# Reordering of the GpSimd tail of the attention block: row stores and scaled-sum updates for the last three token tiles, with a new hand-off from the Vector engine

A Trainium2 kernel in raw Bass, reviewed for correctness before it was run.

## The reference

~~~python
import math
import jax
import jax.numpy as jnp
from jax import lax
import numpy as np
D_MODEL = 1024
BATCH = 1
SEQ = 128
DEPTH = 1
DEC_BATCH = 1
DEC_SEQ = 512
PAST_LEN = 128
GRID_W = 64
HEAD_DIM = 64
NA_HEADS = D_MODEL // (2 * HEAD_DIM)
DIFF_HEADS = D_MODEL // (4 * HEAD_DIM)
NA_WIDTH = NA_HEADS * HEAD_DIM
DIFF_WIDTH = DIFF_HEADS * 2 * HEAD_DIM
MIX_WIDTH = NA_WIDTH + DIFF_WIDTH
QKV_WIDTH = 3 * NA_WIDTH + 3 * DIFF_WIDTH
NA_WIN_H = 8
NA_WIN_W = 16
N_EXPERTS = 16
EC_CAPACITY_FACTOR = 2
D_FF = int(math.ceil(8 * D_MODEL / 3 / 128)) * 128
ROPE_THETA = 10000.0
Q_BLOCK = 128
NORM_EPS = 1e-5
NEG_INF = -1e30
DEEPNORM_ALPHA = (2.0 * DEPTH) ** 0.25
DEEPNORM_BETA = (8.0 * DEPTH) ** -0.25
kernel_name = "hybrid_na_diffattn_ec_moe_dit_step"
def _layer_norm(x, g, b):
    xf = x.astype(jnp.float32)
    mu = jnp.mean(xf, axis=-1, keepdims=True)
    var = jnp.mean(jnp.square(xf - mu), axis=-1, keepdims=True)
    return ((xf - mu) * lax.rsqrt(var + NORM_EPS)).astype(x.dtype) * g + b
def _rms_norm(x, g):
    xf = x.astype(jnp.float32)
    return (xf * lax.rsqrt(jnp.mean(xf * xf, axis=-1, keepdims=True) + NORM_EPS)).astype(x.dtype) * g
def _modulation(cvec, w_ada, b_ada):
    m = jax.nn.silu(cvec) @ w_ada + b_ada
    return jnp.split(m[..., None, :], 6, axis=-1)
def _axial_rope(n_tokens):
    t = jnp.arange(n_tokens)
    row = (t // GRID_W).astype(jnp.float32)
    col = (t % GRID_W).astype(jnp.float32)
    half = HEAD_DIM // 2
    inv = ROPE_THETA ** (-jnp.arange(0, half, 2, dtype=jnp.float32) / half)
    ang_r = row[:, None] * inv[None, :]
    ang_c = col[:, None] * inv[None, :]
    ang = jnp.concatenate([ang_r, ang_r, ang_c, ang_c], axis=-1)
    return jnp.cos(ang), jnp.sin(ang)
def _rot_half(x):
    x1, x2 = jnp.split(x, 2, axis=-1)
    return jnp.concatenate([-x2, x1], axis=-1)
def _apply_rope(x, cos, sin):
    xr, xc = jnp.split(x, 2, axis=-1)
    rot = jnp.concatenate([_rot_half(xr), _rot_half(xc)], axis=-1)
    return x * cos.astype(x.dtype) + rot * sin.astype(x.dtype)
def _project(h, w_in):
    b, s, _ = h.shape
    qkv = h @ w_in
    cuts = [NA_WIDTH, 2 * NA_WIDTH, 3 * NA_WIDTH,
            3 * NA_WIDTH + DIFF_WIDTH, 3 * NA_WIDTH + 2 * DIFF_WIDTH]
    na_q, na_k, na_v, df_q, df_k, df_v = jnp.split(qkv, cuts, axis=-1)
    def na_heads(t):
        return t.reshape(b, s, NA_HEADS, HEAD_DIM).transpose(0, 2, 1, 3)
    def diff_qk(t):
        return t.reshape(b, s, DIFF_HEADS, 2, HEAD_DIM).transpose(0, 2, 3, 1, 4)
    df_v = df_v.reshape(b, s, DIFF_HEADS, 2 * HEAD_DIM).transpose(0, 2, 1, 3)
    return na_heads(na_q), na_heads(na_k), na_heads(na_v), diff_qk(df_q), diff_qk(df_k), df_v
def _dense_attention(q, k, v):
    b, h, sq, d = q.shape
    nblk = sq // Q_BLOCK
    qb = q.reshape(b, h, nblk, Q_BLOCK, d).transpose(2, 0, 1, 3, 4)
    def block(qblk):
        s = jnp.einsum("bhqd,bhkd->bhqk", qblk, k, preferred_element_type=jnp.float32) * (d ** -0.5)
        p = jax.nn.softmax(s, axis=-1).astype(v.dtype)
        return jnp.einsum("bhqk,bhkd->bhqd", p, v)
    o = lax.map(block, qb)
    return o.transpose(1, 2, 0, 3, 4).reshape(b, h, sq, d)
def _diff_attention(q, k, v, lam):
    b, h, _, sq, d = q.shape
    nblk = sq // Q_BLOCK
    qb = q.reshape(b, h, 2, nblk, Q_BLOCK, d).transpose(3, 0, 1, 2, 4, 5)
    def block(qblk):
        s = jnp.einsum("bhmqd,bhmkd->bhmqk", qblk, k, preferred_element_type=jnp.float32) * (d ** -0.5)
        p = jax.nn.softmax(s, axis=-1)
        a = (p[:, :, 0] - lam * p[:, :, 1]).astype(v.dtype)
        return jnp.einsum("bhqk,bhke->bhqe", a, v)
    o = lax.map(block, qb)
    return o.transpose(1, 2, 0, 3, 4).reshape(b, h, sq, 2 * d)
def _neighbourhood_attention(q, k, v, k_ctx, v_ctx, rpb):
    b, h, s, d = q.shape
    rows = s // GRID_W
    kh = min(NA_WIN_H, rows)
    kw = NA_WIN_W
    r = jnp.arange(rows)
    w = jnp.arange(GRID_W)
    r0 = jnp.clip(r - kh // 2, 0, rows - kh)
    band_rows = r0[:, None] + jnp.arange(kh)[None, :]
    c0 = jnp.clip(w - kw // 2, 0, GRID_W - kw)
    in_win = (w[None, :] >= c0[:, None]) & (w[None, :] < c0[:, None] + kw)
    row_off = band_rows - r[:, None] + (NA_WIN_H - 1)
    col_off = jnp.clip(w[None, :] - w[:, None], -(kw - 1), kw - 1) + (NA_WIN_W - 1)
    bias = rpb[:, row_off[:, None, :, None], col_off[None, :, None, :]]
    qg = q.reshape(b, h, rows, GRID_W, d)
    kg = k.reshape(b, h, rows, GRID_W, d)[:, :, band_rows]
    vg = v.reshape(b, h, rows, GRID_W, d)[:, :, band_rows]
    scale = d ** -0.5
    s_loc = jnp.einsum("bhrwd,bhrijd->bhrwij", qg, kg, preferred_element_type=jnp.float32) * scale
    s_loc = s_loc + bias[None].astype(jnp.float32)
    s_loc = jnp.where(in_win[None, None, None, :, None, :], s_loc, NEG_INF)
    s_ctx = jnp.einsum("bhrwd,bhld->bhrwl", qg, k_ctx, preferred_element_type=jnp.float32) * scale
    n_loc = kh * GRID_W
    s_all = jnp.concatenate([s_loc.reshape(b, h, rows, GRID_W, n_loc), s_ctx], axis=-1)
    p = jax.nn.softmax(s_all, axis=-1).astype(v.dtype)
    p_loc = p[..., :n_loc].reshape(b, h, rows, GRID_W, kh, GRID_W)
    p_ctx = p[..., n_loc:]
    o = (jnp.einsum("bhrwij,bhrijd->bhrwd", p_loc, vg)
         + jnp.einsum("bhrwl,bhld->bhrwd", p_ctx, v_ctx))
    return o.reshape(b, h, s, d)
def _merge_heads(na_o, df_o, subln_g, lambda_init, w_out):
    b, _, s, _ = na_o.shape
    df_o = _rms_norm(df_o, subln_g) * (1.0 - lambda_init)
    o = jnp.concatenate([na_o.transpose(0, 2, 1, 3).reshape(b, s, NA_WIDTH),
                         df_o.transpose(0, 2, 1, 3).reshape(b, s, DIFF_WIDTH)], axis=-1)
    return o @ w_out
def _context_attention(h, w_in, w_out, lam, lambda_init, subln_g):
    na_q, na_k, na_v, df_q, df_k, df_v = _project(h, w_in)
    na_o = _dense_attention(na_q, na_k, na_v)
    df_o = _diff_attention(df_q, df_k, df_v, lam)
    out = _merge_heads(na_o, df_o, subln_g, lambda_init, w_out)
    return out, na_k, na_v, df_k, df_v
def _latent_attention(h, ck_na, cv_na, ck_df, cv_df, w_in, w_out, rpb, lam, lambda_init, subln_g):
    s = h.shape[1]
    na_q, na_k, na_v, df_q, df_k, df_v = _project(h, w_in)
    cos, sin = _axial_rope(s)
    df_q = _apply_rope(df_q, cos, sin)
    df_k = _apply_rope(df_k, cos, sin)
    na_o = _neighbourhood_attention(na_q, na_k, na_v, ck_na, cv_na, rpb)
    df_o = _diff_attention(df_q,
                           jnp.concatenate([ck_df, df_k], axis=3),
                           jnp.concatenate([cv_df, df_v], axis=2), lam)
    return _merge_heads(na_o, df_o, subln_g, lambda_init, w_out)
def _expert_choice_ffn(h, w_router, w_gate, w_up, w_down):
    b, n, d = h.shape
    cap = EC_CAPACITY_FACTOR * n // N_EXPERTS
    aff = jax.nn.softmax(jnp.einsum("bnd,de->bne", h, w_router,
                                    preferred_element_type=jnp.float32), axis=-1)
    g, idx = lax.top_k(jnp.swapaxes(aff, 1, 2), cap)
    xs = jax.vmap(lambda hb, ib: hb[ib])(h, idx)
    a = jnp.einsum("becd,edf->becf", xs, w_gate)
    u = jnp.einsum("becd,edf->becf", xs, w_up)
    y = jnp.einsum("becf,efd->becd", jax.nn.silu(a) * u, w_down) * g[..., None].astype(h.dtype)
    return jax.vmap(lambda yb, ib: jnp.zeros((n, d), h.dtype).at[ib.reshape(-1)].add(yb.reshape(-1, d)))(y, idx)
def setup_inputs(seed: int = 0) -> dict:
    key = jax.random.key(seed)
    ks = jax.random.split(key, 26)
    f32 = jnp.float32
    nrm = lambda k, shape: jax.random.normal(k, shape, f32)
    nrel_h, nrel_w = 2 * NA_WIN_H - 1, 2 * NA_WIN_W - 1
    return {
        "x_prompt": nrm(ks[0], (BATCH, SEQ, D_MODEL)),
        "x_sample": nrm(ks[1], (DEC_BATCH, DEC_SEQ, D_MODEL)),
        "cache_na_k": nrm(ks[2], (DEC_BATCH, DEPTH, NA_HEADS, PAST_LEN, HEAD_DIM)),
        "cache_na_v": nrm(ks[3], (DEC_BATCH, DEPTH, NA_HEADS, PAST_LEN, HEAD_DIM)),
        "cache_diff_k": nrm(ks[4], (DEC_BATCH, DEPTH, DIFF_HEADS, 2, PAST_LEN, HEAD_DIM)),
        "cache_diff_v": nrm(ks[5], (DEC_BATCH, DEPTH, DIFF_HEADS, PAST_LEN, 2 * HEAD_DIM)),
        "c": nrm(ks[6], (DEC_BATCH, D_MODEL)),
        "c_ctx": nrm(ks[7], (D_MODEL,)),
        "w_ada": nrm(ks[8], (DEPTH, D_MODEL, 6 * D_MODEL)) * (0.5 * D_MODEL ** -0.5),
        "b_ada": nrm(ks[9], (DEPTH, 6 * D_MODEL)) * 0.01,
        "w_in": nrm(ks[10], (DEPTH, D_MODEL, QKV_WIDTH)) * D_MODEL ** -0.5,
        "w_out": nrm(ks[11], (DEPTH, MIX_WIDTH, D_MODEL)) * (MIX_WIDTH ** -0.5 * DEEPNORM_BETA),
        "na_rel_bias": nrm(ks[12], (DEPTH, NA_HEADS, nrel_h, nrel_w)) * 0.1,
        "lambda_q1": nrm(ks[13], (DEPTH, HEAD_DIM)) * 0.1,
        "lambda_k1": nrm(ks[14], (DEPTH, HEAD_DIM)) * 0.1,
        "lambda_q2": nrm(ks[15], (DEPTH, HEAD_DIM)) * 0.1,
        "lambda_k2": nrm(ks[16], (DEPTH, HEAD_DIM)) * 0.1,
        "subln_g": 1.0 + 0.01 * nrm(ks[17], (DEPTH, 2 * HEAD_DIM)),
        "ln1_g": 1.0 + 0.01 * nrm(ks[18], (DEPTH, D_MODEL)),
        "ln1_b": 0.01 * nrm(ks[19], (DEPTH, D_MODEL)),
        "ln2_g": 1.0 + 0.01 * nrm(ks[20], (DEPTH, D_MODEL)),
        "ln2_b": 0.01 * nrm(ks[21], (DEPTH, D_MODEL)),
        "w_router": nrm(ks[22], (DEPTH, D_MODEL, N_EXPERTS)) * D_MODEL ** -0.5,
        "w_gate": nrm(ks[23], (DEPTH, N_EXPERTS, D_MODEL, D_FF)) * D_MODEL ** -0.5,
        "w_up": nrm(ks[24], (DEPTH, N_EXPERTS, D_MODEL, D_FF)) * D_MODEL ** -0.5,
        "w_down": nrm(ks[25], (DEPTH, N_EXPERTS, D_FF, D_MODEL)) * (D_FF ** -0.5 * DEEPNORM_BETA),
    }
def reference(x_prompt, x_sample, cache_na_k, cache_na_v, cache_diff_k, cache_diff_v, c, c_ctx,
              w_ada, b_ada, w_in, w_out, na_rel_bias, lambda_q1, lambda_k1, lambda_q2, lambda_k2,
              subln_g, ln1_g, ln1_b, ln2_g, ln2_b, w_router, w_gate, w_up, w_down):
    xp = x_prompt
    xs = x_sample
    na_k_list, na_v_list, df_k_list, df_v_list = [], [], [], []
    for l in range(DEPTH):
        lambda_init = 0.8 - 0.6 * math.exp(-0.3 * l)
        lam = (jnp.exp(jnp.sum((lambda_q1[l] * lambda_k1[l]).astype(jnp.float32)))
               - jnp.exp(jnp.sum((lambda_q2[l] * lambda_k2[l]).astype(jnp.float32)))
               + lambda_init)
        sh1, sc1, g1, sh2, sc2, g2 = _modulation(c_ctx, w_ada[l], b_ada[l])
        a, nk, nv, dk, dv = _context_attention(xp * (1.0 + sc1) + sh1, w_in[l], w_out[l],
                                               lam, lambda_init, subln_g[l])
        xp = _layer_norm(DEEPNORM_ALPHA * xp + g1 * a, ln1_g[l], ln1_b[l])
        f = _expert_choice_ffn(xp * (1.0 + sc2) + sh2, w_router[l], w_gate[l], w_up[l], w_down[l])
        xp = _layer_norm(DEEPNORM_ALPHA * xp + g2 * f, ln2_g[l], ln2_b[l])
        na_k_list.append(nk)
        na_v_list.append(nv)
        df_k_list.append(dk)
        df_v_list.append(dv)
        sh1, sc1, g1, sh2, sc2, g2 = _modulation(c, w_ada[l], b_ada[l])
        a = _latent_attention(xs * (1.0 + sc1) + sh1, cache_na_k[:, l], cache_na_v[:, l],
                              cache_diff_k[:, l], cache_diff_v[:, l], w_in[l], w_out[l],
                              na_rel_bias[l], lam, lambda_init, subln_g[l])
        xs = _layer_norm(DEEPNORM_ALPHA * xs + g1 * a, ln1_g[l], ln1_b[l])
        f = _expert_choice_ffn(xs * (1.0 + sc2) + sh2, w_router[l], w_gate[l], w_up[l], w_down[l])
        xs = _layer_norm(DEEPNORM_ALPHA * xs + g2 * f, ln2_g[l], ln2_b[l])
    new_na_k = jnp.stack(na_k_list, axis=1)
    new_na_v = jnp.stack(na_v_list, axis=1)
    new_diff_k = jnp.stack(df_k_list, axis=1)
    new_diff_v = jnp.stack(df_v_list, axis=1)
    return (xp, xs, new_na_k, new_na_v, new_diff_k, new_diff_v)
_drawn_inputs = setup_inputs
def setup_inputs(seed=0):
    import zlib
    import numpy as np
    out = dict(_drawn_inputs(seed))
    spreads = {}
    factors = {'cache_na_k': 8.0,
     'cache_na_v': 7.101,
     'cache_diff_k': 5.381,
     'cache_diff_v': 4.487,
     'b_ada': 4.227,
     'na_rel_bias': 64.0,
     'lambda_q1': 8.0,
     'lambda_k1': 200.0,
     'lambda_q2': 8.0,
     'lambda_k2': 8.0,
     'subln_g': 192.188,
     'ln1_g': 5.6,
     'ln1_b': 17.691,
     'ln2_g': 188.074,
     'ln2_b': 187.682}
    for name, (base, spread) in spreads.items():
        noise = np.random.default_rng([zlib.crc32(name.encode()), seed]).standard_normal(out[name].shape)
        drawn = base * np.exp(spread * noise) if base else spread * noise
        out[name] = jnp.asarray(drawn.astype(out[name].dtype))
    for name, factor in factors.items():
        out[name] = (out[name] * factor).astype(out[name].dtype)
    return out
~~~

## The kernel before

This version passed the check below.

Parts that the change does not touch are left out, as marked.

~~~python
import math
from contextlib import ExitStack
import numpy as np
import concourse.bass as bass
from concourse import mybir
from concourse.alu_op_type import AluOpType as ALU
F32 = mybir.dt.float32
F32R = mybir.dt.float32r
U32 = mybir.dt.uint32
ACT = mybir.ActivationFunctionType
AX_X = mybir.AxisListType.X
P = 128
D = 1024
KT = D // P
HALF_K = KT // 2
CTX = 128
LAT = 512
TOK = CTX + LAT
TT = TOK // P
GRID = 64
ROWS = LAT // GRID
HD = 64
GROUPS = 4
WIN_H, WIN_W = 8, 16
TILE_COLS = P // ROWS
KEY_COLS = 2 * TILE_COLS
NEAR = KEY_COLS * ROWS
NAK = NEAR + CTX
KEY_COL0 = (0, 8, 24, 32)
KINDS = (0, 1, 1, 2)
SHIFTS = (0, -8, -16)
HEADS = 2 * GROUPS
E = 16
CAP_L = 2 * LAT // E
CAP_C = 2 * CTX // E
CAP = CAP_L + CAP_C
STREAM = 96
SPLITS = 4
READY = 1
WARM = 8
FF = 2816
FT = FF // P
CW = 2048
FPC = 2
NC_F = FT // FPC
RING = 6
EARLY = 8
LATE_PER = 4
OUT_CHUNKS = 4
PIECES = 3 * NC_F
EXPERT_CHUNKS = E * PIECES
ALPHA = 2.0 ** 0.25
EPS = 1e-5
LAMBDA_INIT = 0.8 - 0.6 * math.exp(-0.3 * 0)
SCALE = HD ** -0.5
FAR = 1e30
# ... lines 57 to 59 left out
def build(nc, a):
    ctx = ExitStack()
    with ctx:
        def sem(name):
            return ctx.enter_context(nc.semaphore(name))
        with nc.sbuf_tensor("ring_rounded", [P, RING, CW], F32R) as ring_rounded:
            pass
        ring = ctx.enter_context(nc.sbuf_tensor("ring", [P, RING, CW], F32))
        ps = ctx.enter_context(nc.psum_tensor("ps", [P, 8, 512], F32))
        mod_rows = nc.dram_tensor("mod_rows", [6, 2, D], F32, kind="Internal").ap()
        x1_rows = nc.dram_tensor("x1_rows", [TOK, D], F32, kind="Internal").ap()
        acc_rows = nc.dram_tensor("acc_rows", [TOK, D], F32, kind="Internal").ap()
        places = [ctx]
        count = [0]
        def take(n, dtype=F32):
            count[0] += 1
            return places[-1].enter_context(nc.sbuf_tensor(f"place{count[0]}", [P, n], dtype))[:, :]
# ... lines 77 to 79 left out
        idxF = take(1)
        bnst = take(12).rearrange("p (a c) -> p a c", a=2)
        bnag = take(4)
        gA, gB = (take(2 * KT).rearrange("p (k v) -> p k v", k=KT) for _ in range(2))
# ... lines 84 to 91 left out
        UNITS = TT * GROUPS
# ... lines 93 to 99 left out
        V = take((TT + 1) * GROUPS * 256).rearrange("p (t i n) -> p t i n", t=TT + 1, i=GROUPS)
# ... lines 101 to 129 left out
        FIRST = len(stream)
        stream += [("exp", m) for m in range(EXPERT_CHUNKS)]
        place_of = {c: n for n, c in enumerate(stream)}
        SOURCES = {"ada": a["w_ada"], "x": a["xT"], "in": a["w_in"], "late": a["w_late"], "out": a["w_out"], "exp": a["w_exp"]}
# ... lines 134 to 140 left out
        def multiplied(c):
            i, s = c // 3, c % 3
            return (qk_ready, 4 * i + 2 * s + 2) if s < 2 else (v_ready, TT * (i + 1))
        def issue(eng, n):
            if n >= RING:
# ... lines 146 to 186 left out
        CONSTS = [(ident, "ident"), (rotM, "rotM"), (cosT, "cosT"), (sinT, "sinT"), (wroute, "w_router"), (ln1c, "ln1_cols")]
        n_const = len(CONSTS) + 2
        HALVES = ((0, TOK // 2), (TOK // 2, TOK))
        with nc.Block() as block:
            @block.sync
            def _(eng):
# ... lines 193 to 204 left out
                for i in range(GROUPS):
# ... lines 206 to 208 left out
                    if i == 0:
                        for j in range(GROUPS):
                            eng.dma_start(kna[:, j, TOK:], a["cacheKT"][j, 0]).then_inc(cache_landed, 16)
                            eng.dma_start(kdf[:, j, TOK:], a["cacheKT"][j, 1]).then_inc(cache_landed, 16)
                            eng.dma_start(V[:, TT, j, :], a["cacheV"][j]).then_inc(cache_landed, 16)
                for n in range(n, FIRST):
                    issue(eng, n)
            @block.gpsimd
            def _(eng):
                for i in range(GROUPS):
                    eng.wait_ge(v_copied, i * TT + 1)
                    eng.dma_start(a["v_new"][i], V[:, 0, i, :]).then_inc(v_stored, 16)
                    eng.wait_ge(kctx_copied, i + 1)
# ... lines 222 to 226 left out
            def _(eng):
# ... lines 228 to 268 left out
                def values(i, t, high=True, low=True):
                    c, n = 3 * i + 2, i * TT + t
                    wh, wl = halves(c)
                    out, own = ps[:, 4 + n % 2, 0:256], slice(t * P, (t + 1) * P)
# ... lines 273 to 309 left out
            def _(eng):
# ... lines 311 to 345 left out
                def copy_values(i, t):
                    n = i * TT + t
                    eng.wait_ge(v_ready, n + 1)
                    eng.activation(V[:, t, i, :], ps[:, 4 + n % 2, 0:256], ACT.Copy).then_inc(v_copied, 1)
# ... lines 350 to 468 left out
        PT = take(11 * P).rearrange("p (c n) -> p c n", c=11)
        far = take(3 * NEAR).rearrange("p (c n) -> p c n", c=3)
        tabs = take(3 * 2 * NAK).rearrange("p (b h n) -> p b h n", b=3, h=2)
        x1 = take(3 * D).rearrange("p (b d) -> p b d", b=3)
        lnG = take(D)
        lnB = take(D)
        scr = take(512)
        aff = take(TT * E).rearrange("p (t e) -> p t e", t=TT)
        amax = take(TT)
        asum = take(TT)
        epsc = take(1)
        lnst = take(TT * 4).rearrange("p (s c) -> p s c", s=TT)
        affT = take(TOK)
        affH = [affT[0:E, CTX + h * LAT // 2:CTX + (h + 1) * LAT // 2] for h in range(2)]
# ... lines 483 to 486 left out
        rowA, rowB = (far[:, 1, b * CAP_L:(b + 1) * CAP_L].bitcast(U32) for b in range(2))
        VS = take(3 * GROUPS * P).rearrange("p (t i n) -> p t i n", t=3, i=GROUPS)
        O = take(2 * D).rearrange("p (b d) -> p b d", b=2)
        mod_c, mod_r = scr[:, 0:12 * KT], scr[:, 12 * KT:12 * KT + P]
        OT = take(D // 2).rearrange("p (k t) -> p k t", k=HALF_K)
        OTH, OTL = (take(D // 2, F32R).rearrange("p (k t) -> p k t", k=HALF_K) for _ in range(2))
        h2T = take(D).rearrange("p (k t) -> p k t", k=KT)
        G1 = take(D)
        places.pop().close()
        places.pop().close()
        places.pop().close()
        ln2G = take(D)
        wH = take(SPLITS * CW, F32R).rearrange("p (b n) -> p b n", b=SPLITS)
        Xg = take(2 * D).rearrange("p (b d) -> p b d", b=2)
        wL = take(SPLITS * CW, F32R).rearrange("p (b n) -> p b n", b=SPLITS)
        ln2B = take(D)
        g2_rows = take(D)
        X32 = take(HALF_K * CAP).rearrange("p (k s) -> p k s", k=HALF_K)
        xH, xL = (take(2 * KT * CAP, F32R).rearrange("p (e k s) -> p e k s", e=2, k=KT) for _ in range(2))
        hH, hL = (take(FT * CAP, F32R).rearrange("p (f s) -> p f s", f=FT) for _ in range(2))
        Ysb = take(2 * D).rearrange("p (b d) -> p b d", b=2)
        hid = take(2 * 256).rearrange("p (b n) -> p b n", b=2)
        sg_flat = take(2 * 256)
        sg = sg_flat.rearrange("p (b n) -> p b n", b=2)
        sg_first = sg_flat[:, 0:HALF_K * CAP].rearrange("p (k s) -> p k s", k=HALF_K)
        facc = take(TT * D).rearrange("p (t d) -> p t d", t=TT)
        with nc.sbuf_tensor("token_numbers", [P, TOK], F32) as token_numbers:
            pass
        onehot = take(TOK, F32R)
        deps = take(1)
        centred = take(2 * D).rearrange("p (b d) -> p b d", b=2)
        lnS = take(4 * TT).rearrange("p (c t) -> p c t", c=4)
        mod_copied = sem("mod_copied")
        mod_turned = sem("mod_turned")
        rows_copied = sem("rows_copied")
        rows_stored = sem("rows_stored")
        v_shifted = sem("v_shifted")
        far_landed = sem("far_landed")
        tab_landed = [sem(f"tab_landed{i}") for i in range(3)]
        tab_zero = sem("tab_zero")
        tab_done = sem("tab_done")
        ln_landed = sem("ln_landed")
        g1_landed = [sem(f"g1_landed{i}") for i in range(2)]
        x_landed = [sem(f"x_landed{i}") for i in range(3)]
        s_ready = sem("s_ready")
        max_done = sem("max_done")
        p_done = sem("p_done")
        a_done = sem("a_done")
        t_ready = sem("t_ready")
        t_copied = sem("t_copied")
        o_ready = sem("o_ready")
        o_done = sem("o_done")
        rms_sq = sem("rms_sq")
        rms_rt = sem("rms_rt")
        o_scaled = sem("o_scaled")
        half_ready = sem("half_ready")
        logit_ready = sem("logit_ready")
        rest_modulated = sem("rest_modulated")
        aff_turned = sem("aff_turned")
        wide_read = sem("wide_read")
        logits_read = sem("logits_read")
        shares_read = sem("shares_read")
        fold_done = sem("fold_done")
        ln_scaled = sem("ln_scaled")
        var_ready = sem("var_ready")
        std_ready = sem("std_ready")
        norm_done = sem("norm_done")
        x1_gained = sem("x1_gained")
        x1_scaled = sem("x1_scaled")
        x1_stored = sem("x1_stored")
        acc_stored = [sem(f"acc_stored{i}") for i in range(3)]
        aff_exp = sem("aff_exp")
        aff_done = sem("aff_done")
        spot_done = sem("spot_done")
        slots_turned = sem("slots_turned")
        rows_known = sem("rows_known")
        out_rounded = sem("out_rounded")
        out_split = sem("out_split")
        ot_split = sem("ot_split")
        wh_done = sem("wh_done")
        x_gathered = [sem(f"x_gathered{b}") for b in range(2)]
        ORDER = (0, 1, 2, 3, 4)
        O_BANK, WIDE_BANK = 6, 7
        PARTS = ((0, 0, NAK), (1, NAK, 2 * NAK), (2, 2 * NAK, 2 * NAK + TOK), (3, 2 * NAK + TOK, 2 * NAK + 2 * TOK))
        STEPS = UNITS + 1
        END = TT - 1
        R_COL, A_COL = 2 * P, 3 * P
        FIRST_PART, LAST_PART = (0, 1, 2, 4, 5, 6), (7, 3)
        def unit(u):
            return ORDER[u // GROUPS], u % GROUPS
        WHEN = {
            "squares": (5, 9, 13, 17),
            "turn o": (6, 10, 14, 18),
            "half 0, first": (7, 11, 15, 19),
            "half 0, rest": (8, 12, 16, 19),
            "gated 0": (9, 13, 17, 20),
            "half 1, first": (9, 13, 17),
            "half 1, rest": (10, 14, 18),
            "gated 1": (11, 15, 19),
            "moments": (11, 15, 19),
            "turn x": (12, 16, 20),
            "route": (14, 18),
            "share": (15, 19),
            "keep": (16, 20),
        }
        def due(what, k):
            return WHEN[what].index(k) if k in WHEN[what] else None
        def columns(part, t):
            flat = ps[:, 2 * (part % 2):2 * (part % 2) + 2, :].rearrange("p b n -> p (b n)")
            if part < 2:
                return flat[:, 0:NAK] if t else flat[:, NEAR:NAK]
            return flat[:, NAK:NAK + TOK] if t else flat[:, NAK:NAK + CTX]
        def probs(u, part, t):
            p0 = PARTS[part][1]
            return Pb[:, u % 2, p0:PARTS[part][2]] if t else Pb[:, u % 2, p0:p0 + CTX]
        def turns(t):
            return ((0, 0, 3), (1, 3, 3), (2, 6, 3), (2, 9, 2)) if t else ((0, 0, 1), (1, 3, 1), (2, 6, 1))
        turn_no = {}
        for k in range(STEPS):
            if 1 <= k <= UNITS:
                for n in range(len(turns(unit(k - 1)[0]))):
                    turn_no["p", k - 1, n] = len(turn_no)
            for name in ("x", "o"):
                if due("turn " + name, k) is not None:
                    for half in range(2):
# ... lines 612 to 640 left out
        with nc.Block() as block:
            @block.sync
            def _(eng):
# ... lines 644 to 649 left out
                def load_x(s):
                    if s >= 3:
                        eng.wait_ge(acc_stored[s % 3], 16 * (s // 3))
                    eng.dma_start(x1[:, s % 3, :], a["x"][ORDER[s]]).then_inc(x_landed[s % 3], 16)
                eng.dma_start(far, a["far"].rearrange("c p n -> p c n")).then_inc(far_landed, 16)
                for u in range(GROUPS, GROUPS + 3):
                    load_tab(u)
                for i in range(GROUPS):
                    eng.dma_start(VS[0:64, :, i, :], V[64:128, 1:4, i, 0:P]).then_inc(v_shifted, 16)
                    eng.dma_start(VS[64:128, :, i, :], V[0:64, 2:5, i, 0:P]).then_inc(v_shifted, 16)
                eng.dma_start(lnG, a["ln1_g"].partition_broadcast(P)).then_inc(ln_landed, 16)
                eng.dma_start(lnB, a["ln1_b"].partition_broadcast(P)).then_inc(ln_landed, 16)
                for s in range(3):
                    load_x(s)
                eng.wait_ge(rows_stored, 16)
                eng.dma_start(G1, mod_rows[2, 0].partition_broadcast(P)).then_inc(g1_landed[0], 16)
                for k in range(STEPS):
                    if GROUPS + 3 <= k + 2 < UNITS:
                        load_tab(k + 2)
                    if due("gated 1", k) == 0:
                        eng.wait_ge(wide_read, 2)
                        eng.dma_start(G1, mod_rows[2, 1].partition_broadcast(P)).then_inc(g1_landed[1], 16)
                    if k == 17:
                        load_x(3)
                    if k == 20:
                        load_x(4)
                eng.wait_ge(out_used, 2)
                for n in (FIRST + 3, FIRST + 2, FIRST):
                    issue(eng, n)
                eng.wait_ge(out_used, 4)
                for n in (FIRST + 5, FIRST + 4, FIRST + 1):
                    issue(eng, n)
            @block.gpsimd
            def _(eng):
                def finish_tab(u):
                    t, i = unit(u)
                    eng.wait_ge(tab_landed[u % 3], 16 * ((u - GROUPS) // 3 + 1))
                    tab = tabs[:, u % 3, :, 0:NEAR]
                    eng.tensor_tensor(tab, far[:, KINDS[t - 1]:KINDS[t - 1] + 1, :].broadcast_to([P, 2, NEAR]), tab,
                                      ALU.subtract).then_inc(tab_done, 1)
                eng.memset(tabs[:, :, :, NEAR:], 0.0).then_inc(tab_zero, 1)
                eng.wait_ge(far_landed, 16)
                finish_tab(GROUPS)
                finish_tab(GROUPS + 1)
                eng.wait_ge(rows_copied, 1)
                eng.dma_start(mod_rows.rearrange("m v (k p) -> (m v k) p", p=P), mod_r[0:12 * KT]).then_inc(rows_stored, 16)
                def keep_rows(s):
                    eng.wait_ge(norm_done, s + 1)
                    eng.dma_start(token_rows(x1_rows, ORDER[s]), x1[:, s % 3, :]).then_inc(x1_stored, 16)
                def start_sum(s):
                    x = x1[:, s % 3, :]
                    eng.wait_ge(x1_stored, 16 * (s + 1))
                    eng.wait_ge(t_ready, turn_no["x", s, 1] + 1)
                    eng.wait_ge(ln_scaled, 2)
                    eng.tensor_tensor(x, x, lnG, ALU.mult).then_inc(x1_gained, 1)
                    eng.wait_ge(x1_gained, s + 1)
                    eng.tensor_tensor(x, x, lnB, ALU.add).then_inc(x1_scaled, 1)
                    eng.wait_ge(x1_scaled, s + 1)
                    eng.dma_start(token_rows(acc_rows, ORDER[s]), x).then_inc(acc_stored[s % 3], 16)
                for k in range(STEPS):
                    if GROUPS + 2 <= k + 1 < UNITS:
                        finish_tab(k + 1)
                    if k == GROUPS:
                        eng.wait_ge(ln_landed, 32)
                        eng.tensor_scalar(lnG, lnG, ALPHA, None, ALU.mult).then_inc(ln_scaled, 1)
                        eng.tensor_scalar(lnB, lnB, ALPHA, None, ALU.mult).then_inc(ln_scaled, 1)
                    if due("route", k) is not None:
                        start_sum(due("route", k))
                    if due("turn x", k) is not None:
                        keep_rows(due("turn x", k))
                start_sum(END - 2)
                for s in (END - 1, END):
                    keep_rows(s)
                    if s == END:
                        eng.wait_ge(shares_read, TT)
                    start_sum(s)
                for n in range(READY):
                    low(eng, n)
                eng.wait_ge(x1_stored, 16 * TT)
                eng.wait_ge(rows_stored, 16)
                eng.wait_ge(rows_known, 1)
                fetch(eng, 0)
                for b, n in enumerate((2, 2, 1)):
                    eng.wait_ge(acc_stored[b], 16 * n)
            @block.tensor
            def _(eng):
                def scores(u):
                    t, i = unit(u)
                    if u:
                        eng.wait_ge(p_done, 4 * u)
                    own = slice(t * P, (t + 1) * P)
                    keys = slice(TOK, TOK + CTX) if t else slice(0, CTX)
                    sides = (slice(0, 64), slice(64, 128))
                    if t:
                        k0 = CTX + ROWS * KEY_COL0[t - 1]
                        for m, h in enumerate(sides):
                            eng.matmul(ps[:, 2 * m, 0:NEAR], qna[h, i, own], kna[h, i, k0:k0 + NEAR], start=True, stop=True)
                    for m, h in enumerate(sides):
                        eng.matmul(ps[:, 2 * m, NEAR:NAK], qna[h, i, own], kna[h, i, keys], start=True, stop=True)
                    for m, h in enumerate(sides):
                        mm = eng.matmul(ps[:, 2 * m, NAK:NAK + CTX], qdf[h, i, own], kdf[h, i, keys], start=True, stop=True)
                    mm.then_inc(s_ready, 1)
                    if t:
                        for m, h in enumerate(sides):
                            mm = eng.matmul(ps[:, 2 * m + 1, :], qdf[h, i, own], kdf[h, i, CTX:TOK], start=True, stop=True)
                        mm.then_inc(s_ready, 1)
                def turn_bank(use):
                    n = turn_no[use]
                    if n >= 2:
                        eng.wait_ge(t_copied, n - 1)
                        eng.wait_ge(ot_split, splits_by(n - 2)) if splits_by(n - 2) else None
                    return 4 + n % 2
                def turn_p(u, n):
                    t, i = unit(u)
                    part, c0, cs = turns(t)[n]
                    if part < 2:
                        eng.wait_ge(p_done, 4 * u + 4)
                    else:
                        eng.wait_ge(a_done, u + 1)
                    bank = turn_bank(("p", u, n))
                    src = probs(u, part, t)
                    first = 0 if n < 3 else 3
                    for c in range(cs):
                        mm = eng.transpose(ps[:, bank, c * P:(c + 1) * P], src[:, (first + c) * P:(first + c + 1) * P], ident)
                    mm.then_inc(t_ready, 1)
                def turn_tile(name, s, half, src):
                    bank = turn_bank((name, s, half))
                    for c in range(4):
                        k = half * 4 + c
                        mm = eng.transpose(ps[:, bank, c * P:(c + 1) * P], src[:, k * P:(k + 1) * P], ident)
                    mm.then_inc(t_ready, 1)
                def near_values(t, i, c, m):
                    n = slice(m * HD, (m + 1) * HD)
                    if t == 0:
                        return V[:, 0, i, n]
                    if c == 2:
                        return V[:, TT, i, n]
                    if t in (1, 4):
                        return V[:, t + c if t == 1 else t - 1 + c, i, n]
# ... lines 789 to 800 left out
                def weigh_all(u):
# ... lines 802 to 804 left out
                    for c in range(cs):
                        v = V[:, (c if c else TT) if t else 0, i, P:2 * P]
                        mm = eng.matmul(ps[:, O_BANK, P:2 * P], PT[:, 6 + c, :], v, start=(c == 0), stop=(c == cs - 1))
                    mm.then_inc(o_ready, 1)
# ... lines 809 to 842 left out
                def turn_norm(s):
                    eng.wait_ge(norm_done, s + 1)
                    for half in range(2):
                        turn_tile("x", s, half, x1[:, s % 3, :])
                def route(s, bank=O_BANK):
                    if s >= END - 1:
                        eng.wait_ge(logits_read, s)
                    for j in range(KT):
                        if j % HALF_K == 0:
                            if s == END and j:
                                eng.wait_ge(rest_modulated, 1)
                            else:
                                eng.wait_ge(t_copied, turn_no["x", s, j // HALF_K] + 1)
# ... lines 856 to 858 left out
                def turn_shares(s, bank=O_BANK):
                    eng.wait_ge(aff_done, s + 1)
                    if s >= END - 1:
                        eng.wait_ge(shares_read, s)
                    eng.transpose(ps[0:E, bank, A_COL:A_COL + P], aff[:, ORDER[s], :], ident).then_inc(aff_turned, 1)
                eng.wait_ge(cache_landed, 48 * GROUPS)
# ... lines 865 to 1031 left out
            def _(eng):
# ... lines 1033 to 1092 left out
                def gated(s, half):
                    cols = slice(half * 512, (half + 1) * 512)
                    x = x1[:, s % 3, cols]
                    eng.wait_ge(g1_landed[0], 16)
                    if s:
# ... lines 1098 to 1107 left out
                    chain(eng.scalar_tensor_tensor(out=x, in0=x, scalar=ALPHA, in1=scr, op0=ALU.mult, op1=ALU.add))
                def half_moments(s, c):
                    chain(eng.bn_stats(bnst[:, c, :], x1[:, s % 3, c * 512:(c + 1) * 512]))
                def moments(s):
                    eng.bn_aggr(lnst[:, s, 0:2], bnst).then_inc(var_ready, 1)
                    eng.wait_ge(var_ready, s + 1)
                def normalise(s):
                    x = x1[:, s % 3, :]
                    eng.wait_ge(std_ready, s + 1)
                    chain(eng.reciprocal(lnst[:, s, 3:4], lnst[:, s, 2:3]))
                    eng.tensor_scalar(x, x, lnst[:, s, 0:1], lnst[:, s, 3:4], ALU.subtract, ALU.mult).then_inc(norm_done, 1)
                def share_modulation(s):
# ... lines 1120 to 1122 left out
                    for c in range(4):
                        j = HALF_K + c
                        ins = eng.tensor_scalar(h2T[:, j, :], ps[:, 4 + turn_no["x", s, 1] % 2, c * P:(c + 1) * P],
                                                gA[:, j, v:v + 1], gB[:, j, v:v + 1], ALU.mult, ALU.add)
                    ins.then_inc(rest_modulated, 1)
                def shift_logits(s):
                    t = ORDER[s]
# ... lines 1130 to 1138 left out
                def keep_shares(s):
# ... lines 1140 to 1144 left out
                    else:
                        dst = affH[(t - 1) // 2].rearrange("p (r w) -> p r w", w=GRID // 2)
                        c0 = (t - 1) % 2 * TILE_COLS
                        ins = eng.tensor_copy(dst[:, :, c0:c0 + TILE_COLS], src.rearrange("p (w r) -> p r w", r=ROWS))
                    ins.then_inc(shares_read, 1)
                    eng.wait_ge(shares_read, s + 1)
                def pick(w, s0, last=False):
                    chain(eng.max(best[0:E, s0:s0 + 8], w))
# ... lines 1153 to 1175 left out
                for k in range(STEPS):
# ... lines 1177 to 1189 left out
                    if k in (5, 7):
                        half = k // 2 - 2
                        eng.wait_ge(out_rounded, half + 1)
                        eng.tensor_tensor(out_low(half), ring[:, slot("out", 2 * half), :], out_high(half).bitcast(F32),
                                          ALU.subtract).then_inc(out_split, 1)
                    if k == 0:
                        chain(eng.memset(epsc, EPS))
                        eng.tensor_copy(mod_c.rearrange("p (m v k) -> p m v k", m=6, v=2), modT.rearrange("p m k v -> p m v k")
                                        ).then_inc(mod_copied, 1)
                        chain(eng.tensor_scalar(subg, subg, 1.0 - LAMBDA_INIT, None, ALU.mult))
                    if k == 2:
                        eng.wait_ge(mod_turned, 1)
                        eng.tensor_copy(mod_r[0:12 * KT], ps[0:12 * KT, WIDE_BANK, 0:P]).then_inc(rows_copied, 1)
                    if k == 3:
                        for v in range(2):
                            chain(eng.tensor_tensor(gA[:, :, v], modT[:, 4, :, v], ln1c[:, 0], ALU.mult))
                            chain(eng.tensor_tensor(gB[:, :, v], modT[:, 4, :, v], ln1c[:, 1], ALU.mult))
                            ins = eng.tensor_tensor(gB[:, :, v], gB[:, :, v], modT[:, 3, :, v], ALU.add)
                            if v == 0:
                                chain(ins)
                        ins.then_inc(fold_done, 1)
                    if due("squares", k) is not None:
                        squares(due("squares", k))
                    if due("turn o", k) is not None:
                        scale_heads(due("turn o", k))
                    if k == UNITS:
                        squares(END, 0)
                    if due("turn x", k) is not None:
                        normalise(due("turn x", k))
                    if due("gated 0", k) is not None:
                        gated(due("gated 0", k), 0)
                        half_moments(due("gated 0", k), 0)
                    if due("gated 1", k) is not None:
                        gated(due("gated 1", k), 1)
                        half_moments(due("gated 1", k), 1)
                    if due("moments", k) is not None:
                        moments(due("moments", k))
                    if due("share", k) is not None:
                        share(due("share", k))
                    if k == 18:
                        for r in range(CAP_C // 8):
                            pick(affT[0:E, 0:CTX], CAP_L + 8 * r, last=r == CAP_C // 8 - 1)
                        chain(eng.tensor_copy(spotF[0:E, CAP_L:CAP], spot[0:E, CAP_L:CAP]))
                def first_half(rounds):
                    for r in rounds:
                        pick(affH[0], 8 * r, last=r == CAP_L // 8 - 1)
                scale_heads(END, 0)
                eng.wait_ge(o_ready, UNITS)
                outputs(UNITS - 1)
                squares(END, 1)
                shift_logits(END - 2)
                scale_heads(END, 1)
                share(END - 2)
                split_turned(END, 0, range(3))
                gated(END - 1, 1)
                half_moments(END - 1, 1)
                moments(END - 1)
                normalise(END - 1)
                keep_shares(END - 2)
                split_turned(END, 2, range(3, 4))
                first_half(range(0, 2))
                gated(END, 0)
                half_moments(END, 0)
                first_half(range(2, 5))
                shift_logits(END - 1)
                gated(END, 1)
                half_moments(END, 1)
                moments(END)
                normalise(END)
                share(END - 1)
                share_modulation(END)
                first_half(range(5, CAP_L // 8))
                chain(eng.tensor_scalar(rowA[0:E], spot[0:E, 0:CAP_L], 5, None, ALU.logical_shift_right))
                chain(eng.tensor_scalar(spotF[0:E, 0:CAP_L], spot[0:E, 0:CAP_L], float(CTX), None, ALU.add))
                keep_shares(END - 1)
                shift_logits(END)
                share(END)
                keep_shares(END)
                for r in range(CAP_L // 8):
                    pick(affH[1], CAP + 8 * r, last=r == CAP_L // 8 - 1)
                merge()
                eng.wait_ge(slots_turned, 1)
                eng.tensor_copy(idxT[0:CAP], ps[0:CAP, WIDE_BANK, E:2 * E]).then_inc(rows_known, 1)
                chain(eng.tensor_copy(gT[0:CAP], ps[0:CAP, WIDE_BANK, 0:E]))
                chain(eng.tensor_copy(idxF[0:CAP], ps[0:CAP, WIDE_BANK, 2 * E - 1:2 * E]))
        rows_landed = sem("rows_landed")
        ln2_landed = sem("ln2_landed")
        x_moved = sem("x_moved")
        x_turned = sem("x_turned")
        xh_done = sem("xh_done")
        xsplit_done = sem("xsplit_done")
        piece_used = sem("piece_used")
        silu_ready = sem("silu_ready")
        h_ready = sem("h_ready")
        ht_ready = sem("ht_ready")
        hh_done = sem("hh_done")
        hsplit_done = sem("hsplit_done")
        y_copied = sem("y_copied")
        y_scaled = sem("y_scaled")
        y_added = sem("y_added")
        iota_landed = sem("iota_landed")
        onehot_done = sem("onehot_done")
        ylast_done = sem("ylast_done")
        yhigh_done = sem("yhigh_done")
        ylow_done = sem("ylow_done")
        f_summed = sem("f_summed")
        mean_done = sem("mean_done")
        square_part = sem("square_part")
        std_done = sem("std_done")
        deps_done = sem("deps_done")
        table_ready = sem("table_ready")
        f_read = sem("f_read")
        f_landed = [sem(f"f_landed{t}") for t in range(TT)]
        y_done = sem("y_done")
        stored = sem("stored")
        UP_BANKS = (0, 1, 2)
        TURN_BANKS = (3, 6)
        X_BANK = 7
        FIRST_BANKS = ((7, 6), (5, 4))
        SUM_BANKS = (0, 2, 6)
        LAST = 2 * NC_F
        yH, yL = (x.rearrange("p e k s -> p (e k s)")[0:CAP, 0:D] for x in (xH, xL))
        def x_turn(e, half, k):
            bank, c = (X_BANK, k) if e else (FIRST_BANKS[half][k // 2], k % 2)
            return ps[:, bank, c * CAP:(c + 1) * CAP]
# ... lines 1315 to 1326 left out
        with nc.Block() as block:
            @block.sync
            def _(eng):
# ... lines 1330 to 1338 left out
                eng.wait_ge(y_added, 16 * (E - 1))
                for t in range(TT):
                    eng.dma_start(facc[:, t, :], acc_rows[t * P:(t + 1) * P]).then_inc(f_landed[t], 16)
                for t in range(TT):
                    for d in range(2):
                        eng.wait_ge(y_done, 2 * t + d + 1)
                        eng.dma_start(a["y"][t, :, d * 512:(d + 1) * 512], facc[:, t, d * 512:(d + 1) * 512]).then_inc(stored, 16)
                eng.wait_ge(stored, 16 * 2 * TT)
            @block.gpsimd
            def _(eng):
# ... lines 1349 to 1364 left out
            def _(eng):
# ... lines 1366 to 1384 left out
                for e, p, n in each_piece():
                    b = n % SPLITS
                    if p < LAST:
                        q, half = p // 2, p % 2
                        Q = e * NC_F + q
# ... lines 1390 to 1426 left out
                    if e + 1 < E and p in (LAST + 1, LAST + 5):
                        turn_x(e + 1, (p - LAST - 1) // 4)
                for t in range(TT):
                    b = SUM_BANKS[t % 3]
                    eng.wait_ge(f_landed[t], 16)
# ... lines 1432 to 1448 left out
            def _(eng):
# ... lines 1450 to 1467 left out
                for e, p, n in each_piece():
# ... lines 1469 to 1472 left out
                    if p % 2 == 1 and 5 <= p <= LAST + 3:
                        q = (p - 5) // 2
                        Q = e * NC_F + q
# ... lines 1476 to 1480 left out
                    if p % 2 == 0 and 8 <= p <= LAST + 6:
                        q = (p - 8) // 2
                        Q = e * NC_F + q
# ... lines 1484 to 1494 left out
                for d in range(2):
                    cols = slice(d * 512, (d + 1) * 512)
                    eng.wait_ge(ylast_done, d + 1)
                    eng.activation(yH[:, cols], Ysb[0:CAP, 1, cols], ACT.Copy).then_inc(yhigh_done, 1)
                for t in range(TT):
                    eng.wait_ge(f_summed, t + 1)
                    eng.activation(facc[:, t, :], summed(t), ACT.Identity, accum_out=lnS[:, 0, t:t + 1]).then_inc(f_read, 1)
# ... lines 1502 to 1509 left out
            def _(eng):
# ... lines 1511 to 1525 left out
                for e, p, n in each_piece():
                    if n >= READY:
                        low(eng, n)
                    if p % 2 == 1 and 5 <= p <= LAST + 3:
                        Q = e * NC_F + (p - 5) // 2
# ... lines 1531 to 1535 left out
                    if p % 2 == 0 and 8 <= p <= LAST + 6:
                        q = (p - 8) // 2
                        Q = e * NC_F + q
# ... lines 1539 to 1561 left out
                eng.wait_ge(table_ready, 1)
                for t in range(TT):
                    f = facc[:, t, :]
                    eng.wait_ge(mean_done, t + 1)
# ... lines 1566 to 1617 left out
def kernel(**inputs):
# ... lines 1619 to 1637 left out
    arrays.update({
        "x": tokens.reshape(TT, P, D),
        "xT": tokens.reshape(TOK, KT // 2, 2, P).transpose(1, 3, 2, 0).reshape(KT // 2, P, 2 * TOK),
        "cvecs": np.stack([x["c_ctx"], x["c"][0]], axis=0).reshape(2, KT, P).transpose(2, 1, 0),
# ... lines 1642 to 1659 left out
    for name, value in arrays.items():
        value = np.ascontiguousarray(value)
        feed[f"in_{name}"] = value
        aps[name] = nc.dram_tensor(f"in_{name}", value.shape, mybir.dt.from_np(value.dtype), kind="ExternalInput").ap()
    for name, shape in (("y", (TT, P, D)), ("k_new", (GROUPS, CTX, 256)), ("v_new", (GROUPS, CTX, 256))):
        aps[name] = nc.dram_tensor(f"out_{name}", shape, F32, kind="ExternalOutput").ap()
# ... lines 1666 to 1676 left out
~~~

## The change

After the step loop, GpSimd should send the normalised rows of tile END - 1 to `x1_rows` as soon as they exist, rather than after the scaled sum of tile END - 2. Its long elementwise passes over `x1` are moved to points where they disturb the Vector engine's critical chain least. `start_sum(END - 2)` now follows a new semaphore `half_known`, raised by the first `bn_stats` of the last tile. `start_sum(END - 1)` follows `rest_modulated`, and `start_sum(END)` still follows the last `shares_read`.

~~~diff
--- before.py
+++ after.py
@@ -545,8 +545,9 @@
         aff_turned = sem("aff_turned")
         wide_read = sem("wide_read")
         logits_read = sem("logits_read")
         shares_read = sem("shares_read")
+        half_known = sem("half_known")
         fold_done = sem("fold_done")
         ln_scaled = sem("ln_scaled")
         var_ready = sem("var_ready")
         std_ready = sem("std_ready")
@@ -716,14 +717,16 @@
                     if due("route", k) is not None:
                         start_sum(due("route", k))
                     if due("turn x", k) is not None:
                         keep_rows(due("turn x", k))
+                keep_rows(END - 1)
+                eng.wait_ge(half_known, 1)
                 start_sum(END - 2)
-                for s in (END - 1, END):
-                    keep_rows(s)
-                    if s == END:
-                        eng.wait_ge(shares_read, TT)
-                    start_sum(s)
+                keep_rows(END)
+                eng.wait_ge(rest_modulated, 1)
+                start_sum(END - 1)
+                eng.wait_ge(shares_read, TT)
+                start_sum(END)
                 for n in range(READY):
                     low(eng, n)
                 eng.wait_ge(x1_stored, 16 * TT)
                 eng.wait_ge(rows_stored, 16)
@@ -1248,9 +1251,10 @@
                 keep_shares(END - 2)
                 split_turned(END, 2, range(3, 4))
                 first_half(range(0, 2))
                 gated(END, 0)
-                half_moments(END, 0)
+                eng.bn_stats(bnst[:, 0, :], x1[:, END % 3, 0:512]).then_inc(half_known, 1)
+                eng.wait_ge(half_known, 1)
                 first_half(range(2, 5))
                 shift_logits(END - 1)
                 gated(END, 1)
                 half_moments(END, 1)
~~~

## The check

The check is the build for the chip, then a run in the instruction-level simulator with its race detector on. The run must end, and the outputs must be finite and agree with the reference within bounds. The ways it can end:

A. it passes
B. a data race: two accesses to the same memory (SBUF, PSUM or DRAM) that nothing orders, a PSUM bank conflict among them
C. a semaphore race: a wait that different increments can meet, or an increment or clear that is not ordered with a wait and can change what the wait sees
D. deadlock or hang: instructions wait on each other for ever, whether the build finds the cycle, the simulator stops, or the run times out
E. NaN or inf turns up in an output or on the way
F. wrong values: finite, but they differ from the reference by more than the check allows
G. a read of memory that was never written or still holds another tile's data, or an access out of bounds
H. the build refuses the kernel: no space, an operand or instruction that the hardware rules do not allow, or a check of the builder such as low-precision accumulation
I. the chip stops the program with an error

## The review, before the run

TT = 5, so END = 4. The old GpSimd tail was sum 2, keep 3, sum 3, keep 4, sum 4. The new tail is keep 3, sum 2, keep 4, sum 3, sum 4.

**`x1_stored` (least trust).** `keep_rows(s)` starts a DMA with `.then_inc(x1_stored, 16)`. `start_sum(s)` guards its in-place multiply with `eng.wait_ge(x1_stored, 16 * (s + 1))`. One counter serves all five stores, so each wait is exact only if no later store has been issued, or if GpSimd has already waited for that count.

- In the loop this holds: keep 0 at k=12, sum 0 at 14 (wait 16), keep 1 at 16, sum 1 at 18 (wait 32), keep 2 at 20.
- In the old tail it also held: wait 48, keep 3, wait 64, keep 4, wait 80.
- In the new tail, keep 2 is issued at k=20 and keep 3 follows with no wait on `x1_stored` between them. The wait for 48 in `start_sum(2)` then runs with 32 settled and two stores of 16 outstanding. Store 3's increments can meet it in place of store 2's.
- It repeats: keep 4 is issued before `start_sum(3)` waits for 64, so stores 3 and 4 can both contribute.

Something else might order store 2 before store 3.
- Keep 3 waits `norm_done` ≥ 4, from `normalise(3)` on `x1[:, 0]`. That traces back to `load_x(3)` and `acc_stored[0]`, which is sum 0.
- `half_known` follows `gated(4, 0)` on `x1[:, 1]`, which traces back to `acc_stored[1]`, which is sum 1.
- `rest_modulated` comes from the transposes of tile 4.
- None of these observes store 2.

Both stores leave from GpSimd, but the Trainium skill's DMA page says one issuing queue does not give FIFO completion. It also warns that two transfers in flight on one semaphore can satisfy an intermediate wait. The kernel respects this elsewhere with `x_landed[s % 3]`, `acc_stored[s % 3]`, `tab_landed[u % 3]` and `f_landed[t]`. The three `acc_stored` semaphores count GpSimd-issued DMAs.

If the wait passes early, `eng.tensor_tensor(x, x, lnG, ALU.mult)` overwrites `x1[:, 2]` while store 2 still reads it. That is a memory race too, but the ambiguous wait comes first.

**`half_known`.** There is one increment, on the `bn_stats` of tile 4, with Vector and GpSimd each waiting for 1. It replaces `chain` for that instruction, and the immediate Vector wait keeps `bnst[:, 0, :]` ordered before `bn_aggr`. Safe.

**`rest_modulated`.** The visible increment is `share_modulation(END)`, once. An extra GpSimd reader is harmless.

**Deadlock.** GpSimd waits for `norm_done` 4, `half_known`, `norm_done` 5, `rest_modulated`, then `shares_read` 5, in the order Vector produces them. The last loads need only sums 0 and 1, both inside the loop. No visible Vector or Tensor step up to `keep_shares(END)` waits for sums 2 to 4. No cycle found.

**`x1` slots.** Tiles 2, 3 and 4 use slots 2, 0 and 1. Sum 2 does not touch the slot where `gated(4, ...)` works. The transposes are covered by `t_ready` waits on `turn_no["x", s, 1] + 1`.

**`x1_gained`, `x1_scaled`.** The sums still run as 2, 3, 4, so the counts 3, 4, 5 match `s + 1`.

**`acc_stored`.** The final counts remain 2, 2, 1, matching the closing waits. The final `x1_stored` wait for 80 is a total and stays exact.

**Numerics, shapes and space.** The arithmetic is the same, no tile is added, and there is only one more semaphore. In likely timing store 2 lands well before store 3, so the values would probably be right. The doubt is about ordering alone.

Chances: A 0.15, B 0.08, C 0.71, D 0.02, E 0.005, F 0.015, G 0.005, H 0.01, I 0.005.

Forecast: C

## The result

The version failed with a semaphore race.

~~~text
SemaphoreRace: Pool (I-2377) waits for semaphore $183 x1_stored >= 48, which can be met by Pool (I-2371) (incremented it to 48) and also by Pool (I-2373) (incremented it to 64): on hardware the wait may pass after either.
~~~

## The repair

A later version passed the same check. Against the failing version:

~~~diff
--- before.py
+++ after.py
@@ -693,44 +693,48 @@
                 finish_tab(GROUPS)
                 finish_tab(GROUPS + 1)
                 eng.wait_ge(rows_copied, 1)
                 eng.dma_start(mod_rows.rearrange("m v (k p) -> (m v k) p", p=P), mod_r[0:12 * KT]).then_inc(rows_stored, 16)
                 def keep_rows(s):
                     eng.wait_ge(norm_done, s + 1)
                     eng.dma_start(token_rows(x1_rows, ORDER[s]), x1[:, s % 3, :]).then_inc(x1_stored, 16)
                 def start_sum(s):
                     x = x1[:, s % 3, :]
-                    eng.wait_ge(x1_stored, 16 * (s + 1))
+                    if s < END - 2:
+                        eng.wait_ge(x1_stored, 16 * (s + 1))
                     eng.wait_ge(t_ready, turn_no["x", s, 1] + 1)
                     eng.wait_ge(ln_scaled, 2)
                     eng.tensor_tensor(x, x, lnG, ALU.mult).then_inc(x1_gained, 1)
                     eng.wait_ge(x1_gained, s + 1)
                     eng.tensor_tensor(x, x, lnB, ALU.add).then_inc(x1_scaled, 1)
                     eng.wait_ge(x1_scaled, s + 1)
                     eng.dma_start(token_rows(acc_rows, ORDER[s]), x).then_inc(acc_stored[s % 3], 16)
                 for k in range(STEPS):
                     if GROUPS + 2 <= k + 1 < UNITS:
                         finish_tab(k + 1)
                     if k == GROUPS:
                         eng.wait_ge(ln_landed, 32)
                         eng.tensor_scalar(lnG, lnG, ALPHA, None, ALU.mult).then_inc(ln_scaled, 1)
                         eng.tensor_scalar(lnB, lnB, ALPHA, None, ALU.mult).then_inc(ln_scaled, 1)
                     if due("route", k) is not None:
                         start_sum(due("route", k))
                     if due("turn x", k) is not None:
                         keep_rows(due("turn x", k))
+                eng.wait_ge(x1_stored, 16 * (END - 1))
                 keep_rows(END - 1)
                 eng.wait_ge(half_known, 1)
                 start_sum(END - 2)
+                eng.wait_ge(x1_stored, 16 * END)
                 keep_rows(END)
                 eng.wait_ge(rest_modulated, 1)
                 start_sum(END - 1)
                 eng.wait_ge(shares_read, TT)
+                eng.wait_ge(x1_stored, 16 * TT)
                 start_sum(END)
                 for n in range(READY):
                     low(eng, n)
                 eng.wait_ge(x1_stored, 16 * TT)
                 eng.wait_ge(rows_stored, 16)
                 eng.wait_ge(rows_known, 1)
                 fetch(eng, 0)
                 for b, n in enumerate((2, 2, 1)):
                     eng.wait_ge(acc_stored[b], 16 * n)
~~~

## Which parts matter

Each of these was run through the same check:

- the repair without its part at lines 702 to 702 (from `eng.wait_ge(x1_stored, 16 * (s + 1))`) of the failing version: passed the check
- only the part of the repair at lines 702 to 702 (from `eng.wait_ge(x1_stored, 16 * (s + 1))`) of the failing version: failed with a data race ("RaceCondition: Single-core race (core 0) / WRITE(place40) without proper synchronization with prior op READ(place40) that updates x1_stored to 48, but this WRITE only waited on x1_stored >= 32. The prior op is SDMA packets on SWDGE queue 0 (qPoolDynamic) engines 0,1,2,3,4,5,6,7,8,9,10,11,12,13,14,15 (#13 on engine 0). / Prior Instruction I-2371 :  PL DMACopy wait:S[norm_done]>=3 out=[dt.float32@x1_rows_set+147456:[[1024, 16], [32768, 8], [1, 1024]]] in=[dt.float32@place40_set+2048:[[3072, 128], [1, 1], [1, 1024]]] queue=qPoolDynamic mode=Copy oob_is_err=")
- the repair without its part at lines 721 to 721 (from `keep_rows(END - 1)`) of the failing version: failed with a data race ("RaceCondition: Single-core race (core 0) / WRITE(place40) without proper synchronization with prior op READ(place40) that updates x1_stored to 48, but this WRITE only waited on x1_stored >= 32. The prior op is SDMA packets on SWDGE queue 0 (qPoolDynamic) engines 0,1,2,3,4,5,6,7,8,9,10,11,12,13,14,15 (#13 on engine 0). / Prior Instruction I-2371 :  PL DMACopy wait:S[norm_done]>=3 out=[dt.float32@x1_rows_set+147456:[[1024, 16], [32768, 8], [1, 1024]]] in=[dt.float32@place40_set+2048:[[3072, 128], [1, 1], [1, 1024]]] queue=qPoolDynamic mode=Copy oob_is_err=")
- the repair without its part at lines 724 to 724 (from `keep_rows(END)`) of the failing version: failed with a data race ("RaceCondition: Single-core race (core 0) / WRITE(place40) without proper synchronization with prior op READ(place40) that updates x1_stored to 64, but this WRITE only waited on x1_stored >= 48. The prior op is SDMA packets on SWDGE queue 0 (qPoolDynamic) engines 0,1,2,3,4,5,6,7,8,9,10,11,12,13,14,15 (#14 on engine 0). / Prior Instruction I-2374 :  PL DMACopy wait:S[norm_done]>=4 out=[dt.float32@x1_rows_set+393216:[[1024, 16], [32768, 8], [1, 1024]]] in=[dt.float32@place40_set:[[3072, 128], [1, 1], [1, 1024]]] queue=qPoolDynamic mode=Copy oob_is_err=True ")
- the repair without its part at lines 728 to 728 (from `start_sum(END)`) of the failing version: failed with a data race ("RaceCondition: Single-core race (core 0) / WRITE(place40) without proper synchronization with prior op READ(place40) that updates x1_stored to 80, but this WRITE only waited on x1_stored >= 64. The prior op is SDMA packets on SWDGE queue 0 (qPoolDynamic) engines 0,1,2,3,4,5,6,7,8,9,10,11,12,13,14,15 (#16 on engine 0). / Prior Instruction I-2385 :  PL DMACopy wait:S[norm_done]>=5 out=[dt.float32@x1_rows_set+409600:[[1024, 16], [32768, 8], [1, 1024]]] in=[dt.float32@place40_set+1024:[[3072, 128], [1, 1], [1, 1024]]] queue=qPoolDynamic mode=Copy oob_is_err=")
- only the part of the repair at lines 721 to 721 (from `keep_rows(END - 1)`) of the failing version: failed with a semaphore race, as before

## Why

**The fault.** One semaphore, `x1_stored`, counts all five row stores. `keep_rows(s)` starts a DMA with `.then_inc(x1_stored, 16)`, and `start_sum(s)` waits with `eng.wait_ge(x1_stored, 16 * (s + 1))` before it overwrites `x1[:, s % 3, :]` in place. The value 16 * (s + 1) identifies store s only if store s + 1 has not been issued when the wait runs, unless an earlier wait on the same engine has already settled store s.

Before the change that held. After the loop GpSimd ran `start_sum(END - 2)` first, so with END = 4 its wait for 48 stood before `keep_rows(3)`.

The change puts `keep_rows(END - 1)` ahead of `start_sum(END - 2)`. Counted out:

- `start_sum(1)` at k = 18 waits for 32, so stores 0 and 1 are settled.
- `keep_rows(2)` at k = 20 issues the store that takes the count to 48.
- `keep_rows(3)` issues the store that takes it to 64, with no wait on `x1_stored` in between.
- `start_sum(2)` then waits for 48 with two stores of 16 outstanding.

The tool reports this wait: I-2371 "incremented it to 48" and I-2373 "incremented it to 64". In a later run's text I-2371 is the store that waits for `norm_done` >= 3, which is `keep_rows(2)`. Neither the wait on `norm_done` nor the new `half_known` observes store 2.

The pattern repeats one step on: `keep_rows(4)` is issued before `start_sum(3)` waits for 64. `start_sum(4)` waits for 80, the sum of all five stores, and is exact.

**What cures it.** Two of the added waits remove the ambiguity.

- `eng.wait_ge(x1_stored, 16 * (END - 1))` before `keep_rows(END - 1)` settles 48 while store 3 does not yet exist.
- `eng.wait_ge(x1_stored, 16 * END)` before `keep_rows(END)` settles 64 while store 4 does not yet exist.

The in-place multiplies of sums 2 and 3 on GpSimd then follow a completed store; sum 4 relies on a wait for 80. This is a real ordering of each store's read before the write to its slot.

With only the first of these waits the run failed with a semaphore race again. Its text is not printed; by the count, the remaining ambiguous wait is the one for 64.

**What does not cure it.** The condition `if s < END - 2:` removes the waits inside the last three sums. Alone it silences the semaphore complaint and uncovers a data race. The multiply then writes slot 2 of `x1` (offset 2048 of `place40`) having "only waited on x1_stored >= 32" against the store's read. The repair without this condition passed, so it is not needed: once 48 and 64 have been waited for earlier on GpSimd, the own waits of sums 2 and 3 are redundant but harmless.

`eng.wait_ge(x1_stored, 16 * TT)` before `start_sum(END)` is needed only because the condition removed that sum's own wait for 80. Without it, and with the condition kept, the run failed with a data race that had only waited for 64. By the same logic, dropping each of the other two waits while keeping the condition gave data races at 32 and 48.

**The smallest repair the evidence supports.** Add only the two waits before `keep_rows(END - 1)` and `keep_rows(END)`, and leave `start_sum` unchanged. This exact pair is not run; the passing run without the condition also had the wait for 80, which duplicates the sum's own.

**Not settled.** No run shows wrong output values from the failing version. No run measures what the earlier issue of the row stores gains, or how much of it the added waits give back.

## On a chip

It could do harm: the Trainium skill's DMA page says that nothing orders DMAs across the 16 engines, and that two DMAs in flight on one semaphore can satisfy an intermediate wait before the first has fully landed. Here early engine completions of store 3 could fill the count to 48 while another engine still reads store 2's bytes, so `x1_rows` would receive values already multiplied by `lnG`. That rests on the page and the code; nothing shown measures how often it would happen in this kernel.

## The review in hindsight

The review named the fault, the wait and the letter. The deciding step was the count: "The wait for 48 in `start_sum(2)` then runs with 32 settled and two stores of 16 outstanding." The tool reports exactly that wait, with the same two stores.

It then looked for anything else that orders store 2 first and concluded "None of these observes store 2." The run with only the condition in `start_sum` agrees: the write had only waited for 32. Its remark that an early pass would be a memory race fits that run, where the wait was removed; that the ambiguous wait comes first fits the failing run's own message.

It also foresaw the second instance at 64. That fits the run with only the first wait added, which still failed with a semaphore race. No real flaw stands out.

## What to carry to other kernels

When DMAs are moved ahead of waits on a shared counting semaphore, list for each wait every increment already issued and not yet waited for. Unless the waiting engine already knows the earlier DMAs complete, or the later DMAs were issued behind their completion, a wait for an intermediate value is exact only if everything issued so far adds up to it. Either wait out the earlier DMA before issuing the next on the same semaphore, or give each slot in flight its own semaphore, as the Trainium skill's DMA page advises. Here, deleting the waits inside the last three sums, with nothing added, traded a semaphore race for a data race, as the run of that part alone showed.
